# A change to a kernel

A Trainium2 kernel in raw Bass. Each change is traced through the code before it is run; then its result is given, and at the end why.

## The inputs

From the reference program:

~~~python
D_MODEL = 1024
BATCH = 1
SEQ = 256
DEPTH = 2
N_Q_HEADS = 8
N_KV_HEADS = 2
HEAD_DIM = 128
Q_GROUP = N_Q_HEADS // N_KV_HEADS
ATTN_WIDTH = N_Q_HEADS * HEAD_DIM
KV_WIDTH = N_KV_HEADS * HEAD_DIM
ROPE_AXIS_DIM = HEAD_DIM // 2
ROPE_THETA = 10000.0
GRID_W = 64
Q_BLOCK = 128
LRU_WIDTH = D_MODEL
LRU_BLOCKS = 8
LRU_BLOCK_W = LRU_WIDTH // LRU_BLOCKS
CONV_WIDTH = 4
CONV_PAD_LEFT = 2
CONV_PAD_RIGHT = 1
LRU_C = 8.0
N_BRANCHES = 2
IN_WIDTH = ATTN_WIDTH + 2 * KV_WIDTH + 2 * LRU_WIDTH + N_BRANCHES * D_MODEL
D_FF = 2816
N_EXPERTS = 8
TOP_K = 2
EXPERT_FF = 3584
N_DENSE = (DEPTH + 1) // 2
N_MOE = DEPTH // 2
N_MOD = 6
NORM_EPS = 1e-6
MEM_LEN = 256
MLA_HEADS = 6
MLA_NOPE = 64
MLA_ROPE = 32
MLA_V = 64
MLA_Q_RANK = 256
MLA_KV_RANK = 128
DIFF_HEADS = 6
DIFF_HD = 32
MOBA_HEADS = 4
MOBA_HD = 64
MOBA_BLOCK = 256
MOBA_TOPK = 3
MOBA_Q_CHUNK = 32
CROSS_HEADS = 4
CROSS_HD = D_MODEL // CROSS_HEADS
D_FF_2 = 4 * D_MODEL
EPS = 1e-6
NEG = -1e30
C_Q = MLA_Q_RANK
def setup_inputs(seed=0):
    out = dict(first_inputs(seed))
    for name, value in second_inputs(seed + 1).items():
        if name != "x":
            out[name + "_2"] = value
    return out
def setup_inputs(seed=0):
    import zlib
    import numpy as np
    out = dict(_drawn_inputs(seed))
    spreads = {}
    factors = {'q_norm_gain': 7.28,
     'k_norm_gain': 8.0,
     'lru_b_a': 8.0,
     'lru_b_x': 7.102,
     'router_b': 5.774,
     'attn_norm_2': 3.421,
     'mla_q_norm_2': 8.0,
     'mla_kv_norm_2': 8.0,
     'diff_lambda_q1_2': 3.888,
     'diff_lambda_k1_2': 8.0,
     'diff_sub_norm_2': 5.497,
     'cross_norm_2': 8.0,
     'mem_norm_2': 8.0,
     'final_norm_2': 2.878}
    for name, (base, spread) in spreads.items():
        noise = np.random.default_rng([zlib.crc32(name.encode()), seed]).standard_normal(out[name].shape)
        drawn = base * np.exp(spread * noise) if base else spread * noise
        out[name] = __import__('jax').numpy.asarray(drawn.astype(out[name].dtype))
    for name, factor in factors.items():
        out[name] = (out[name] * factor).astype(out[name].dtype)
    return out
~~~

## The kernel

This version passes the check below. Parts that the changes do not touch are left out, as marked.

~~~python
from contextlib import ExitStack
import math
import numpy as np
import concourse.bass as bass
from concourse import mybir
F32 = mybir.dt.float32
F32R = mybir.dt.float32r
I32 = mybir.dt.int32
ACT = mybir.ActivationFunctionType
ALU = mybir.AluOpType
X = mybir.AxisListType.X
P = 128
T = 256
TT = T // P
D = 1024
# ... lines 16 to 24 left out
FF, EXPERTS, EFF = 2816, 8, 3584
# ... lines 26 to 28 left out
EXTRA = TOP_K * T // (P + 1)
TURNS = EXPERTS + EXTRA
# ... lines 31 to 45 left out
RING_A, RING_B, RING_MIX = 5, 7, 4
GROUPS = EFF // 512
# ... lines 48 to 104 left out
    (name, c), half = MIX_ITEMS[n // 2], n % 2
# ... lines 106 to 110 left out
def ffn_steps():
    steps = []
    for j in range(FT + 2):
        if j < FT:
            steps.append(("in", j))
        if j >= 3 and j % 2:
            steps.append(("out", (j - 3) // 2))
    return steps
def expert_slots():
    order = []
    for g in range(GROUPS):
        order += [("gate", g), ("up", g)]
        if g:
            order.append(("down", g - 1))
    return order + [("down", GROUPS - 1)]
def expert_events():
# ... lines 127 to 134 stand in the diff
            events.append(("turn", GROUPS - 1))
        if (what, g, half) == ("down", TURN_AT - 1, 1):
            events.append(("back",))
    return events
def head_and_tail():
    events = expert_events()
    cut = events.index(("piece", 3 * 2 * GROUPS - 5, "up", GROUPS - 1, 1)) + 1
    return events[:cut], events[cut:]
def piece_key(what, g, half):
    return ("moe_" + what if half else "moe_" + what + "_first", g)
# ... lines 145 to 147 left out
def fill_at(s):
    if s < 6:
        return s // 2 + 1, s % 2, 2
    if s in VALUE_STEPS:
        i = VALUE_STEPS.index(s)
# ... lines 153 to 160 left out
class Tiles:
    def __init__(self):
        self.value, self.who, self.nth, self.bank, self.rotation = {}, {}, {}, {}, []
# ... lines 164 to 291 left out
    def experts(self):
# ... lines 293 to 295 left out
        for e in range(TURNS):
# ... lines 297 to 301 left out
        for half in range(2):
            self.add(("no_gather", half), "acc")
        self.expert_part(tail, TURNS - 1)
        for i in range(2 * TT):
            self.add(("last_scatter", i), "dve")
    def expert_part(self, events, e):
        for kind, *at in events:
# ... lines 309 to 317 stand in the diff
                self.add(("back", e), "acc")
    def transposes(self, name, l):
# ... lines 320 to 336 left out
    def add(self, key, who):
        self.value[key] = len(self.value) + 1
        self.who[key] = who
        if who != "acc":
            self.bank[key] = len(self.rotation)
            self.rotation.append(key)
            self.count[who] += 1
            self.nth[key] = self.count[who]
# ... lines 345 to 413 left out
        self.first_half, self.slot, self.ready, self.before = [], [], [], []
# ... lines 415 to 441 left out
        self.at = {key: n for n, key in enumerate(self.items)}
# ... lines 443 to 448 left out
        for half in range(2):
            self.add((name, l, c, half), mix_done_key(l, MIX_AT[name, c] + half))
    def add(self, key, last_read):
        self.items.append(key)
        self.last_read.append(last_read)
# ... lines 454 to 457 left out
    grid_w, theta, half = 64, 10000.0, HD // 4
# ... lines 459 to 465 left out
    half = ROPE // 2
    f = np.float32
    return np.power(f(10000.0), -np.arange(half, dtype=f) / f(half)).astype(f).reshape(1, half)
def program(nc, I, out):
    plan, stream = Tiles(), Stream()
    with ExitStack() as ctx:
        sems = {}
        def sem(name):
            if name not in sems:
                sems[name] = ctx.enter_context(nc.semaphore(name))
            return sems[name]
# ... lines 477 to 480 left out
        assert arena_cols % (4 * HALF_LINE) == HALF_LINE
        ring_mem = ctx.enter_context(nc.sbuf_tensor("ring", [P, RING_A, SLOT], F32))
# ... lines 483 to 489 stand in the diff
            def cut(self, *shape):
                n = int(np.prod(shape))
                v = arena[:, self.pos:self.pos + n]
                self.pos += n
                assert self.pos <= self.end, "the arena is full"
                if len(shape) == 1:
                    return v
                names = "abcd"[:len(shape)]
                return v.rearrange(f"p ({' '.join(names)}) -> p {' '.join(names)}",
                                   **dict(zip(names, shape)))
# ... lines 500 to 566 left out
        mix_hi_early, mix_hi_late = rounded("mix_hi_early", sg_at, 2048), rounded("mix_hi_late", pp_at + HALF_LINE, 2048)
        hT_hi, hT_lo = rounded("hT_hi", sg_at + 2048 + 3 * HALF_LINE, KD, T), rounded("hT_lo", TT * D, KD, T)
        merged_hi, merged_lo = rounded("merged_hi", sg_at + 2048 + 3 * HALF_LINE, KD, T), rounded("merged_lo", TT * D, KD, T)
        attn_hi, attn_lo = rounded("attn_hi", lru_at + SLOT + KD * T, KD, T), rounded("attn_lo", qT_at, KD, T)
        lru_hi = rounded("lru_hi", lru_at + SLOT, KD, T)
        lru_lo = rounded("lru_lo", gx_at, KD, T)
        mod_row = Region(TT * D, KD * T).cut(4, 512)
        tmp1 = Region(xc_at + D, D).cut(2, 512)
        blank = Region(gx_at, D).cut(D)
# ... lines 576 to 579 left out
        hidden_split_moe = rounded("hidden_split_moe", free_at + 2 * HALF_LINE, 2, 512)
        xn_moe = expert.cut(TT, D)
        rows_moe = xn_moe[:, 0]
        to_slots = Region(rope1_at, TT * P).cut(TT, P)
        to_tokens_at = expert.pos
        to_tokens = expert.cut(T)
# ... lines 586 to 599 stand in the diff
        weights_hi = rounded("weights_hi", hi_at + HALF_LINE, HI_BUFFERS, 2048)
        ring_rest = nc.alloc_sbuf_tensor_at("ring_rest", [P, RING_A, SLOT], F32R,
                                            offset=ring_offset)
        late_rest = rounded("late_rest", late_at, 2, SLOT)
        xg_hi, xg_lo = rounded("xg_hi", TT * D, KD, P), rounded("xg_lo", TT * D + KD * P, KD, P)
        xg = Region(TT * D + KD * P, KD * P).cut(KD, P)
        before_me, all_ones = (Region(y_at + i * P, P).cut(P) for i in range(2))
        gain_row = Region(TT * D, D).cut(D)
        rpp = Region(y_at + 2 * TT * P, 512)
        rw = rpp.cut(KD, EXPERTS)
        rb = rpp.cut(EXPERTS)
        comb = Region(small_at, 22).cut(TT, TURNS)
        place = Region(small_at + 22, 24).cut(TT, TURNS + 1)
# ... lines 613 to 621 left out
        row_sum, row_index = rpp.cut(2 * TT), rsm_at.cut(2 * TT).bitcast(I32)
# ... lines 623 to 710 left out
        ready = [sem(f"slot{h // 2}_{h % 2}_landed") for h in range(2 * RING_B)]
        pe_done = sem("pe_done")
        emptied = {"act": sem("act_emptied"), "dve": sem("dve_emptied")}
        acc_emptied = sem("acc_emptied")
# ... lines 715 to 718 left out
        def bank(key):
            return ps[:, 4 + plan.bank[key] % 4, :]
        def acc(t, c):
            return ps[:, 2 * t + c, :]
        def wait_emptied(eng, key):
            eng.wait_ge(emptied[plan.who[key]], plan.nth[key])
# ... lines 725 to 822 left out
        def step_at(key_of, e, back=0):
            return (value[key_of(1)] - (1 + back) * turn_steps) + e * turn_steps
# ... lines 825 to 830 left out
        def piece_slot(p):
            what, g, half = moe_pieces[p]
            return stream.at["moe", what, 0, g]
        def piece_cols(mem, p):
            what, g, half = moe_pieces[p]
# ... lines 836 to 882 left out
        def _(sp):
            for t in range(TT):
                sp.dma_start(x[:, t], I["x"][0, t * P:(t + 1) * P, :]).then_inc(sem(f"x_landed_{t}"), 16)
            def load(n):
                if stream.items[n][0] == "hold":
                    return
                if stream.before[n]:
                    sp.wait_ge(pe_done, max(value[stream.last_read[b]] for b in stream.before[n]))
                for dst, src in source(stream.items[n]):
                    sp.dma_start(dst, src).then_inc(ready[stream.first_half[n]], 16)
            for n in range(stream.before_experts):
                load(n)
            per_turn = 3 * GROUPS
            slot_per_turn = 16 * per_turn // RING_B
            def load_turn(turn, expert, first):
                for i in range(per_turn):
                    n = stream.before_experts + i
                    s = stream.slot[n]
                    if not first:
                        before = stream.last_read[stream.before[n + per_turn][-1]]
# ... lines 903 to 911 stand in the diff
                        sp.wait_ge(sem("lru_dir_done"), 2 * L)
                        sp.wait_ge(sem("xn_ready"), 3 * 2 * L)
                    what, g = expert_slots()[i]
                    dst, src = expert_source(what, expert, g, slot_mem(s))
                    sp.dma_start(dst, src).then_inc(ready[2 * s], 16)
            def skip_turn(e):
                for n in range(stream.before_experts + per_turn - RING_B, stream.before_experts + per_turn):
# ... lines 919 to 924 stand in the diff
            extra = extra_turns(sp)
            with sp.Fori(EXPERTS, TURNS) as e:
                with sp.If(extra - e > -EXPERTS):
                    load_turn(e, expert_of_turn(sp, e), False)
                with sp.Else():
                    skip_turn(e)
            sp.wait_ge(pe_done, value["moe_up", TURNS - 1, GROUPS - 1])
            sp.dma_start(gain_row, I["final_gain"].rearrange("(o n) -> o n", o=1).partition_broadcast(P))\
                .then_inc(sem("final_gain_landed"), 16)
            for n in range(stream.before_experts + TURNS * per_turn, len(stream.items)):
                load(n)
            for t in range(TT):
                sp.wait_ge(sem("out_ready"), t + 1)
                sp.dma_start(out[0, t * P:(t + 1) * P, :], x[:, t]).then_inc(sem("out_stored"), 16)
            sp.wait_ge(sem("out_stored"), 16 * TT)
        @block.gpsimd
        def _(pool):
# ... lines 942 to 946 left out
            def load(dst, src, name):
                pool.dma_start(dst, src).then_inc(sem(name), 16)
# ... lines 949 to 957 left out
            for i, name in enumerate(("rope_cos", "rope_sin")):
                load(rope1[:, i], I[name].rearrange("(t p) f -> p t f", p=P), "rope1_landed")
            for l in range(L):
                if l:
                    pool.wait_ge(sem("x_part_ready"), 4 * 2)
                load(gains1[:, 0], wide(I["q_norm_gain"][l]), "gains_landed")
                load(gains1[:, 1], wide(I["k_norm_gain"][l]), "gains_landed")
                for i, v in enumerate((2, 5)):
                    load(gb[0:1, i], I["b_mod"][l:l + 1, v * D:(v + 1) * D], "gates_landed")
                if l == 0:
                    pool.wait_ge(pe_done, value["yl", 0, 3])
# ... lines 969 to 974 stand in the diff
            pool.iota(slot_index.bitcast(I32), pattern=[[1, P]], base=0, channel_multiplier=0)\
                .then_inc(sem("route_constants"), 1)
            pool.memset(all_ones, 1.0).then_inc(sem("route_constants"), 1)
# ... lines 978 to 988 stand in the diff
            load(posk_i, I["positions_2"].partition_broadcast(P), "setup2_landed")
            for t in range(TT):
                load(posq_i[:, t:t + 1], I["positions_2"][:, t * P:(t + 1) * P].rearrange("o p -> p o"),
                     "setup2_landed")
            load(inv_freq, I["inv_freq"].partition_broadcast(P), "setup2_landed")
            for l in range(L):
                for i, name in enumerate(("diff_lambda_q1_2", "diff_lambda_k1_2",
                                          "diff_lambda_q2_2", "diff_lambda_k2_2")):
                    load(lams[:, l, i], wide(I[name][l]), "setup2_landed")
# ... lines 998 to 1008 left out
            load(gain_row2, wide(I["final_norm_2"]), "final_norm_landed")
        @block.tensor
        def _(pe):
            freed_seen = {}
            def open_bank(key):
                n = plan.bank[key]
                if n >= 4:
                    before = plan.rotation[n - 4]
                    who, nth = plan.who[before], plan.nth[before]
                    if freed_seen.get(who, 0) < nth:
                        pe.wait_ge(emptied[who], nth)
# ... lines 1020 to 1039 left out
            def turn(name, l, src, sem_name, before):
# ... lines 1041 to 1118 left out
            def mix_out(l, act):
                if acc_uses[0]:
                    pe.wait_ge(acc_emptied, acc_uses[0])
# ... lines 1122 to 1178 left out
            def product_acc_2(l, n, act, order, split):
                pe.wait_ge(acc_emptied, acc_uses[0])
# ... lines 1181 to 1322 left out
            for l in range(L):
                if l:
                    keep_busy(open_bank(("tr1", l, 0)), 8)
                    turn("tr1", l, xn, "xn_ready", 3 * 2 * l)
                    pe.wait_ge(acc_emptied, acc_uses[0])
# ... lines 1328 to 1383 left out
                pe.wait_ge(acc_emptied, acc_uses[0])
                keep_busy(acc(0, 0), 3 if l else 12)
                hT_ready("tr2", l)
                def down(w, act, m, first, last):
# ... lines 1388 to 1392 left out
                if l == 0:
                    for n, (kind, j) in enumerate(steps_ffn):
# ... lines 1395 to 1407 left out
                        else:
                            if j == 0:
                                pe.wait_ge(acc_emptied, acc_uses[0])
# ... lines 1411 to 1450 left out
            def open_at(key_of, e):
                before = plan.rotation[plan.bank[key_of(1)] - 4]
                who = plan.who[before]
                pe.wait_ge(emptied[who], (plan.nth[before] - turn_empties[who]) + e * turn_empties[who])
                return bank(key_of(1))
            def scatter(b, t, c, y_part):
                hot = to_tokens_hot[:, t * P:(t + 1) * P]
                pe.matmul(b, hot, y_part, start=True, stop=False)
                done(pe.matmul(b, hot, y_lo[:, c], start=False, stop=True))
# ... lines 1460 to 1468 left out
            def expert_part(events, e, back=0):
# ... lines 1470 to 1482 left out
                def down(p, g):
                    half = moe_pieces[p][2]
                    pe.wait_ge(sem("moe_rest_ready"), of_turn_at(p + 1, n_pieces, e, back))
                    if g == 0 and half == 0:
                        pe.wait_ge(acc_emptied, base_acc + 1 + e)
                    if g < GROUPS - 1:
                        if half == 0:
                            pe.wait_ge(sem("hidden_moe_ready"), of_turn_at(g + 1, GROUPS + 1, e, back))
                    else:
                        pe.wait_ge(sem("hidden_moe_ready"), of_turn_at(g + 1 + half, GROUPS + 1, e, back))
                    hi = weights_hi[:, p % HI_BUFFERS].rearrange("p (m n) -> p m n", m=2)
                    lo = piece_cols(rest_mem(stream.slot[piece_slot(p)]), p).rearrange("p (m n) -> p m n", m=2)
                    for m in range(2):
                        at = (2 * half + m) * P
                        for q, (w, sx) in enumerate([(hi, 0), (lo, 0), (hi, 1)]):
                            for c in range(2):
                                mm = pe.matmul(acc(0, c), hidden_split_moe[:, sx, at:at + P],
                                               w[:, m, c * 512:(c + 1) * 512],
                                               start=(g == 0 and half == 0 and m == 0 and q == 0),
                                               stop=(g == GROUPS - 1 and half == 1 and m == 1 and q == 2))
                    done(mm)
                for kind, *at in events:
                    if kind == "piece":
                        p, what, g, half = at
                        if what == "down":
                            down(p, g)
                        else:
# ... lines 1510 to 1522 stand in the diff
                        for m in range(4):
                            mm = pe.transpose(acc(1, 1)[:, m * P:(m + 1) * P], hidden_moe[:, m * P:(m + 1) * P], ident)
                        done(mm)
                    else:
                        pe.wait_ge(sem("weighted_ready"), 1 + e)
                        for t in range(TT):
                            mm = pe.transpose(acc(1, 0)[:, t * P:(t + 1) * P], weighted[:, t], ident)
                        done(mm)
            def expert_turn(e):
                pe.wait_ge(sem("slot_rows_landed"), 16 * e)
                for half in range(2):
                    b = open_at(lambda i: ("gather", i, half), e)
                    for i in range(4):
                        k = 4 * half + i
                        mm = pe.transpose(b[:, i * P:(i + 1) * P], rows_moe[:, k * P:(k + 1) * P], ident)
# ... lines 1538 to 1540 left out
            def skipped(e):
                pe.wait_ge(pe_done, (value["moe_up", 0, GROUPS - 1] - turn_steps) + e * turn_steps)
                pe.sem_inc(pe_done, turn_steps)
# ... lines 1544 to 1547 left out
            for j in range(4):
                wait_emptied(pe, plan.rotation[plan.bank["first_gather", 0] + 1 - j])
# ... lines 1550 to 1552 left out
            pe.wait_ge(pe_done, value["moe_up", TURNS - 1, GROUPS - 1])
            pe.sem_inc(pe_done, 2)
            expert_part(moe_tail, TURNS, 1)
            freed_seen["dve"] = plan.nth["moe_up", TURNS - 1, 0]
            freed_seen["act"] = plan.nth["moe_gate", TURNS - 1, 0]
            keep_busy(open_bank(("last_scatter", 0)), 8)
# ... lines 1559 to 1565 stand in the diff
            for l in range(L):
                if l == 0:
                    keep_busy(open_bank(("tr3", l, 0)), 20)
                turn("tr3", l, xn2, "xn2_ready", 3 * 3 * l)
# ... lines 1570 to 1585 left out
                turn("trm", l, mem_nat, "mem_normed", 0)
# ... lines 1587 to 1612 left out
                pe.wait_ge(acc_emptied, acc_uses[0])
# ... lines 1614 to 1675 left out
                pe.wait_ge(acc_emptied, acc_uses[0])
# ... lines 1677 to 1718 left out
        def _(act):
# ... lines 1720 to 1725 left out
            def empty(ins, key):
                taken[0] += 1
                assert plan.who[key] == "act" and plan.nth[key] == taken[0], key
                ins.then_inc(emptied["act"], 1)
# ... lines 1730 to 1781 left out
            def copy_memory(l, step):
                key = memory_steps(l)[step]
                act.wait_ge(pe_done, value[key])
                if key[0] == "ck":
                    dst = ckT[:, 2 * key[2]:2 * key[2] + 2].rearrange("p i n -> p (i n)")
                else:
                    dst = cv[:, key[3], 0:512]
                f(dst, ps[:, step % 4, :], ACT.Copy).then_inc(sem("memory_copied"), 1)
# ... lines 1790 to 1832 left out
            def load(dst, src, name):
                act.dma_start(dst, src).then_inc(sem(name), 16)
# ... lines 1835 to 1870 left out
            for l in range(L):
# ... lines 1872 to 1915 left out
                act.wait_ge(emptied["act"], taken[0])
# ... lines 1917 to 1932 left out
                act.wait_ge(emptied["act"], taken[0])
# ... lines 1934 to 1938 left out
                def lru_gates(d):
# ... lines 1940 to 1947 left out
                    act.wait_ge(emptied["act"], taken[0])
# ... lines 1949 to 1970 left out
                    f(merged_hi[:, 2 * j:2 * j + 2], hT[:, 2 * j:2 * j + 2], ACT.Copy)\
                        .then_inc(sem("merged_rounded"), 1)
# ... lines 1973 to 1979 stand in the diff
                lru_gates(0)
                act.wait_ge(sem("xc_ready"), KD * (l + 1))
# ... lines 1982 to 2043 left out
                def round_hidden(j):
                    act.wait_ge(emptied["dve"], plan.nth["ffn", j])
# ... lines 2046 to 2054 left out
                else:
# ... lines 2056 to 2067 left out
                    for n, (kind, j) in enumerate(steps_ffn):
                        if n + 2 < len(steps_ffn):
                            round_weights(n + 2)
                        if kind == "in":
                            b = full(act, ("ffn", j))
                            if j >= 4:
                                act.wait_ge(emptied["dve"], plan.nth["ffn", j - 4])
# ... lines 2075 to 2077 left out
                            if j == FT - 1:
                                round_hidden(j)
# ... lines 2080 to 2087 stand in the diff
                for k in range(4):
                    ins = f(xg[:, k], b[:, k * P:(k + 1) * P], ACT.Identity,
                            scale=scale[:, k:k + 1], bias=shift[:, k:k + 1])
                ins.then_inc(emptied["act"], 1)
# ... lines 2092 to 2102 left out
            def round_last_hidden(e, half):
                if half == 0:
                    act.wait_ge(pe_done, step_at(lambda i: ("moe_T", i, GROUPS - 1), e, 1))
                else:
                    act.wait_ge(pe_done, step_at(lambda i: ("moe_down", i, GROUPS - 2), e, 1))
                    act.wait_ge(sem("hidden_moe_ready"), of_turn_at(GROUPS, GROUPS + 1, e, 1))
                f(hidden_split_moe[:, 0, half * 256:half * 256 + 256], acc(1, 1)[:, half * 256:half * 256 + 256],
                  ACT.Copy).then_inc(sem("hidden_moe_rounded"), 1)
            def expert_head(e):
                for kind, *at in moe_head:
                    if kind == "piece":
                        p, what, g, half = at
                        if (what, half) == ("gate", 1):
                            act.wait_ge(pe_done, step_at(lambda i: ("moe_gate", i, g), e))
                            if g:
                                act.wait_ge(emptied["dve"], nth_at(lambda i: ("moe_up", i, g - 1), e))
# ... lines 2119 to 2128 stand in the diff
                    else:
                        act.wait_ge(pe_done, step_at(lambda i: ("back", i), e))
                        f(to_tokens, acc(1, 0)[:, 0:T], ACT.Copy, accum_out=slot_weight)\
                            .then_inc(sem("to_tokens_ready"), 1)
            def expert_turn(e):
                round_weights_of(0, e)
                evict_tokens(bank(("gather", 1, 0)), step_at(lambda i: ("gather", i, 0), e))
                act.wait_ge(emptied["act"], nth_at(lambda i: ("gather", i, 0), e))
                round_tokens(0)
                round_weights_of(1, e)
                act.wait_ge(emptied["dve"], nth_at(lambda i: ("gather", i, 1), e))
                round_tokens(1)
                round_last_hidden(e, 0)
                round_weights_of(2, e)
# ... lines 2143 to 2149 stand in the diff
                act.wait_ge(emptied["act"], (plan.nth["moe_gate", 0, GROUPS - 1] - n) + e * n)
                act.sem_inc(emptied["act"], n)
                act.wait_ge(sem("hidden_moe_rounded"), e * (GROUPS + 1) - 2)
# ... lines 2153 to 2159 stand in the diff
            evict_tokens(bank(("first_gather", 0)), value["first_gather", 0])
            act.wait_ge(emptied["act"], plan.nth["first_gather", 0])
            round_tokens(0)
            act.wait_ge(emptied["dve"], plan.nth["first_gather", 1])
# ... lines 2164 to 2170 stand in the diff
            for half in range(2):
                round_last_hidden(TURNS, half)
            for n in range(2):
# ... lines 2174 to 2180 stand in the diff
                f(gained_junk[:, 2 * t], x[:, t], ACT.Square, accum_out=st[:, 8 + t:9 + t]).then_inc(sem("x_squared"), 1)
                act.wait_ge(sem("x_gained"), t + 1)
# ... lines 2183 to 2187 left out
            for l in range(L):
# ... lines 2189 to 2199 left out
                act.wait_ge(emptied["act"], taken[0])
# ... lines 2201 to 2318 left out
        def _(dve):
# ... lines 2320 to 2325 left out
            def empty(ins, key):
                taken[0] += 1
                assert plan.who[key] == "dve" and plan.nth[key] == taken[0], (key, taken[0])
                ins.then_inc(emptied["dve"], 1)
            def tt(o, a, b, op):
                return dve.tensor_tensor(o, a, b, op)
# ... lines 2332 to 2340 left out
            def norm_tile(t, src, dst, name):
                inverse_deviation(t)
                for a, z in ((0, D),) if t == 0 else ((0, 512), (512, D)):
                    ts(dst[:, t, a:z], src[:, t, a:z], rstd[:, t:t + 1], ALU.mult).then_inc(sem(name), 1)
# ... lines 2345 to 2358 left out
            def add_branch(order, step, gate, tmp, before_last, after):
                base = parts_added[0]
                parts_added[0] += len(order)
                for i, (t, c) in enumerate(order):
# ... lines 2363 to 2365 left out
                    xs, added = x[:, t, c * 512:(c + 1) * 512], acc(t, c)
# ... lines 2367 to 2371 left out
                    tt(xs, xs, added, ALU.add).then_inc(sem("x_part_ready"), 1)
                after()
                dve.wait_ge(sem("x_part_ready"), base + len(order))
                dve.sem_inc(acc_emptied, 1)
# ... lines 2376 to 2381 left out
            def attention(units, b, l):
                n = len(units)
                probs = probs1 if b == 1 else probs2
                for s in range(n + 3):
                    if s < n:
                        kind, h = units[s]
                        for half in range(2 if kind == "diff" else 1):
# ... lines 2389 to 2391 left out
                            if b == 2:
# ... lines 2393 to 2401 left out
                                dve.wait_ge(emptied["dve"], taken[0])
# ... lines 2403 to 2405 left out
                    if 0 <= s - 1 < n:
                        kind, h = units[s - 1]
                        halves = 2 if kind == "diff" else 1
                        for half in range(halves):
# ... lines 2410 to 2413 left out
                            else:
                                dve.wait_ge(emptied["act"], plan.nth[key])
# ... lines 2416 to 2430 left out
                    if 0 <= s - 2 < n and (b != 2 or s >= n):
# ... lines 2432 to 2435 left out
                        dst = (probsT1 if b == 1 else probsT2)[plan.unit[b, l, u] % 2]
# ... lines 2437 to 2460 left out
                    if b == 2 and s == DIFF_H + 3:
                        dve.wait_ge(emptied["dve"], taken[0])
# ... lines 2463 to 2532 left out
            for l in range(L):
# ... lines 2534 to 2648 left out
                for j in range(5):
                    b = full(dve, ("trq", l, j))
                    dst = qT[:, 2 * j:2 * j + 2] if j < 4 else kT
# ... lines 2652 to 2660 left out
                dve.sem_inc(sem("forward_read"), 1)
# ... lines 2662 to 2664 left out
                dve.sem_inc(sem("lru_dir_done"), 1)
                dve.sem_inc(sem("lru_out_ready"), 1)
# ... lines 2667 to 2680 left out
                for c in range(2):
                    rest_of_piece(29 + 2 * c)
                    for j in range(2 * c, 2 * c + 2):
# ... lines 2684 to 2686 left out
                        dve.wait_ge(emptied["dve"], taken[0])
# ... lines 2688 to 2696 left out
                dve.sem_inc(sem("merged"), 1)
# ... lines 2698 to 2750 left out
            dve.wait_ge(emptied["dve"], taken[0])
# ... lines 2752 to 2781 left out
            dve.wait_ge(emptied["dve"], taken[0])
# ... lines 2783 to 2787 left out
            def tokens_hot(e):
                dve.wait_ge(sem("to_tokens_ready"), 1 + e)
                ts(to_tokens_hot[:, :], to_tokens, 0.0, ALU.is_gt).then_inc(sem("to_tokens_hot_ready"), 1)
# ... lines 2791 to 2796 left out
            def rest_of_routing():
# ... lines 2798 to 2810 left out
                for t in range(TT):
                    dve.tensor_copy(comb[:, t, EXPERTS:TURNS], of_turn_sum[:, TT + t])
                    ins = ts(place[:, t, EXPERTS:TURNS], of_turn_sum[:, t], float(P + 1), ALU.subtract)
# ... lines 2814 to 2826 left out
                ts(row_index, row_sum, 1.0, ALU.mult).then_inc(sem("row_index_ready"), 1)
                dve.wait_ge(sem("row_index_ready"), 1)
            scale, shift = modc[:, 1, 3 * KD:4 * KD], modc[:, 1, 2 * KD:3 * KD]
            def gated_y(before):
                dve.wait_ge(pe_done, before)
# ... lines 2832 to 2839 stand in the diff
                def rest(half):
                    dve.wait_ge(sem("xg_rounded"), (half + 1) + e * 2)
# ... lines 2842 to 2848 left out
                ins.then_inc(emptied["dve"], 1)
# ... lines 2850 to 2855 left out
                   weights_hi[:, p % HI_BUFFERS].bitcast(F32), ALU.subtract).then_inc(sem("moe_rest_ready"), 1)
            def rest_of_hidden(nth, a, z, e, back=0):
# ... lines 2858 to 2865 stand in the diff
                    if kind == "piece":
                        p, what, g, half = at
                        if (what, half) == ("up", 1):
                            dve.wait_ge(pe_done, step_at(lambda i: ("moe_up", i, g), e))
                            dve.wait_ge(emptied["act"], nth_at(lambda i: ("moe_gate", i, g), e))
                            tt(hidden_moe, silu_moe, bank(("moe_up", 0, g)), ALU.mult).then_inc(emptied["dve"], 1)
                            if g == TURN_AT - 2:
                                dve.wait_ge(sem("to_slots_ready"), 1 + e)
                                for t in range(TT):
                                    ins = ts(weighted[:, t], to_slots[:, t], comb[:, t, bass.ds(e, 1)], ALU.mult)
                                ins.then_inc(sem("weighted_ready"), 1)
                                dve.wait_ge(sem("weighted_ready"), 1 + e)
# ... lines 2878 to 2891 stand in the diff
                        tokens_hot(e + 1)
            def expert_turn(e):
                rest_of_weights_of(0, e)
                rest_of_tokens(bank(("gather", 1, 1)), step_at(lambda i: ("gather", i, 1), e), e)
                rest_of_hidden(GROUPS, 0, 256, e, 1)
                rest_of_weights_of(1, e)
# ... lines 2898 to 2906 stand in the diff
                dve.wait_ge(emptied["dve"], (plan.nth["moe_up", 0, GROUPS - 1] - n) + e * n)
                dve.sem_inc(emptied["dve"], n)
                dve.sem_inc(sem("moe_rest_ready"), n_pieces)
# ... lines 2910 to 2927 stand in the diff
            rest_of_hidden(GROUPS + 1, 256, 512, TURNS, 1)
# ... lines 2929 to 2938 stand in the diff
                    xs = x[:, t, c * 512:(c + 1) * 512]
                    empty(tt(xs, xs, b, ALU.add), ("last_scatter", 2 * t + c))
                dve.wait_ge(emptied["dve"], taken[0])
# ... lines 2942 to 2952 left out
            dve.sem_inc(sem("x_final"), 1)
# ... lines 2954 to 2993 left out
            for l in range(L):
# ... lines 2995 to 3034 left out
                dve.wait_ge(emptied["dve"], taken[0])
# ... lines 3036 to 3048 left out
                dve.sem_inc(sem("mla_assembled"), 1)
# ... lines 3050 to 3068 left out
                dve.sem_inc(emptied["dve"], 2)
# ... lines 3070 to 3144 left out
~~~

## The check

Each version is built for the chip and then run in the instruction-level simulator with its race detector on. The run must end, and the outputs must be finite and agree with the reference within bounds. A version can fail by a data race, a semaphore race, a deadlock, NaN or inf, wrong values, a read of memory that it has not written, or a refusal by the build. The simulator fills memory that was never written with NaN and refuses most reads of bytes that still belong to an earlier tile. The race detector takes semaphore waits and drains, with what follows from them, as order. Queue order serves between TensorE's matmuls and transposes, except in the row-tile case below; on another engine it does not order a compute instruction's write after an earlier compute instruction's read, whatever the distance. It also counts as data races, when nothing orders them, two engines on one PSUM bank and 32-partition quadrant, reads included; two matmuls from different row tiles of one tiling mode into one bank and quadrant; and two Pool instructions in which different Q7 cores both read or both write the same 16 partitions, the cores being counted from each operand's start partition. A wait on an engine's compute instruction covers its earlier compute instructions. Most reads of SBUF or PSUM bytes last written under another tensor's name are refused, padding included.

## Change 1, to the kernel above

~~~diff
--- before.py
+++ after.py
@@ -127,8 +127,6 @@
     events, pieces = [], [(what, g, half) for what, g in expert_slots() for half in range(2)]
     for p, (what, g, half) in enumerate(pieces):
         events.append(("piece", p, what, g, half))
-        if what == "up" and half and g < 2:
-            events.append(("scatter", g))
         if (what, half) == ("gate", 1) and g:
             events.append(("turn", g - 1))
         if (what, g, half) == ("down", GROUPS - 2, 0):
@@ -309,9 +307,6 @@
             if kind == "piece":
                 name, g = piece_key(*at[1:])
                 self.add((name, e, g), {"moe_gate": "act", "moe_up": "dve"}.get(name, "acc"))
-            elif kind == "scatter":
-                for t in range(TT):
-                    self.add(("scatter", e, at[0], t), "dve")
             elif kind == "turn":
                 self.add(("moe_T", e, at[0]), "acc")
             else:
@@ -483,7 +478,9 @@
         def rounded(name, at, *shape):
             return nc.alloc_sbuf_tensor_at(name, [P, *shape], F32R, offset=arena_offset + 4 * at)
         ps = ctx.enter_context(nc.psum_tensor("ps", [P, 8, 512], F32))
-        slot_rows = nc.dram_tensor("slot_rows", (TURNS * P, D), F32).ap()
+        slot_rows, y_rows = (nc.dram_tensor(name, (TURNS * P, D), F32).ap() for name in ("slot_rows", "y_rows"))
+        def rows_of_turn(table, e):
+            return table.rearrange("(e p) d -> e p d", p=P)[bass.ds(e, 1)].rearrange("e p d -> p (e d)")
         class Region:
             def __init__(self, start, size):
                 self.pos, self.end = start, start + size
@@ -586,14 +583,14 @@
         slot_index = expert.cut(P)
         y_at = expert.pos
         y_slots = expert.cut(D)
-        weighted = Region(y_at, TT * P).cut(TT, P)
         y_hi_at = expert.pos
+        weighted = Region(y_hi_at, TT * P).cut(TT, P)
         expert.cut(512)
         route_at = expert.pos
         silu_moe, hidden_moe = expert.cut(512), expert.cut(512)
         hi_at = expert.pos
         expert.cut(HI_BUFFERS * 2048 + HALF_LINE)
-        y_hi, y_lo = rounded("y_hi", y_hi_at, 512), rounded("y_lo", y_at, 2, 512)
+        y_lo = rounded("y_lo", y_at, 2, 512)
         last_y_hi = rounded("last_y_hi", route_at, 2, 512)
         to_tokens_hot = rounded("to_tokens_hot", to_tokens_at, T)
         slot_weight = sums[:, 0, 0:1]
@@ -903,9 +900,10 @@
                         sp.wait_ge(pe_done, (value[before] - turn_steps) + turn * turn_steps)
                         if i == 0:
                             sp.wait_ge(sem("rows_scattered"), 16 * 2 * TT)
-                            rows_of_turn = slot_rows.rearrange("(e p) d -> e p d", p=P)[bass.ds(turn, 1)]
-                            sp.dma_start(rows_moe, rows_of_turn.rearrange("e p d -> p (e d)"))\
+                            sp.dma_start(rows_moe, rows_of_turn(slot_rows, turn))\
                                 .then_inc(sem("slot_rows_landed"), 16)
+                        if i == RING_B + expert_slots().index(("down", 0)):
+                            sp.dma_start(rows_of_turn(y_rows, turn - 1), y_slots).then_inc(sem("y_stored"), 16)
                     elif stream.before[n]:
                         sp.wait_ge(pe_done, max(value[stream.last_read[b]] for b in stream.before[n]))
                     else:
@@ -919,6 +917,8 @@
                     s = stream.slot[n]
                     sp.wait_ge(ready[2 * s], (stream.ready[n] - slot_per_turn) + e * slot_per_turn)
                     sp.sem_inc(ready[2 * s], slot_per_turn)
+                sp.sem_inc(sem("y_stored"), 16)
+            sp.sem_inc(sem("y_stored"), 16)
             load_turn(0, 0, True)
             with sp.Fori(1, EXPERTS) as e:
                 load_turn(e, e, False)
@@ -969,6 +969,7 @@
                     link(pool.memset(blank, 0.0))
                     for e in range(TURNS):
                         load(slot_rows[e * P:(e + 1) * P, :], blank, "slot_rows_blank")
+                        load(y_rows[e * P:(e + 1) * P, :], blank, "slot_rows_blank")
             pool.wait_ge(sem("merged"), L)
             load(rw, I["router_w"][0].rearrange("(k p) e -> p k e", p=P), "router_landed")
             load(rb, wide(I["router_b"][0]), "router_landed")
@@ -978,11 +979,17 @@
             pool.wait_ge(sem("route_constants"), 2)
             pool.affine_select(out=before_me, in_=all_ones, compare_op=ALU.is_gt, fill=0.0, base=0,
                                pattern=[[1, P]], channel_multiplier=-1).then_inc(sem("route_constants"), 1)
-            pool.wait_ge(sem("slot_rows_blank"), 16 * TURNS)
+            pool.wait_ge(sem("slot_rows_blank"), 32 * TURNS)
             pool.wait_ge(sem("row_index_ready"), 1)
             for n in range(2 * TT):
                 pool.indirect_dma_start(slot_rows, bass.IndirectOffsetOnAxis(row_index[:, n:n + 1], 0),
                                         xn_moe[:, n % TT], None).then_inc(sem("rows_scattered"), 16)
+            pool.wait_ge(sem("y_stored"), 16 * TURNS)
+            for n in range(2 * TT):
+                if n >= TT:
+                    pool.wait_ge(sem("y_added"), n - TT + 1)
+                pool.indirect_dma_start(xn_moe[:, n % TT], None, y_rows,
+                                        bass.IndirectOffsetOnAxis(row_index[:, n:n + 1], 0)).then_inc(sem("y_back"), 16)
             pool.wait_ge(pe_done, value["moe_down", TURNS - 1, GROUPS - 1])
             load(mem_nat, I["mem_2"][0].rearrange("(t p) d -> p t d", p=P), "mem_landed")
             pool.wait_ge(emptied["dve"], plan.nth["last_scatter", 2 * TT - 1])
@@ -1510,13 +1517,6 @@
                             if half == 0:
                                 b = open_at(lambda i: ("moe_" + what, i, g), e)
                             project(b, p, g)
-                    elif kind == "scatter":
-                        c = at[0]
-                        if c == 0:
-                            pe.wait_ge(sem("to_tokens_hot_ready"), 1 + e)
-                        pe.wait_ge(sem("y_split_ready"), (c + 1) + e * 2)
-                        for t in range(TT):
-                            scatter(open_at(lambda i: ("scatter", i, c, t), e), t, c, y_hi[:, :])
                     elif kind == "turn":
                         g = at[0]
                         pe.wait_ge(emptied["dve"], nth_at(lambda i: ("moe_up", i, g), e, back))
@@ -1559,7 +1559,7 @@
             pe.wait_ge(sem("to_tokens_hot_ready"), 1 + TURNS)
             for i in range(2 * TT):
                 if i < 2:
-                    pe.wait_ge(sem("y_split_ready"), 2 * TURNS + i + 1)
+                    pe.wait_ge(sem("y_split_ready"), i + 1)
                 scatter(open_bank(("last_scatter", i)), i // 2, i % 2, last_y_hi[:, i % 2])
             pe.wait_ge(acc_emptied, base_acc + 1 + TURNS)
             acc_uses[0] += TURNS + 1
@@ -1973,7 +1973,7 @@
                 g0, sg0, ya0, yl0 = (MIX_AT[name, 0] for name in ("gx", "sg", "ya", "yl"))
                 round_piece(g0 + 3)
                 if l:
-                    act.wait_ge(sem("slot_rows_blank"), 16 * TURNS)
+                    act.wait_ge(sem("slot_rows_blank"), 32 * TURNS)
                 gelu(0)
                 gelu(1)
                 modulation(l, 5)
@@ -2080,8 +2080,8 @@
             act.wait_ge(sem("top_gap"), 1)
             f(gap[:, 4:8], gap[:, 0:4], ACT.Sigmoid).then_inc(sem("top_weights"), 1)
             scale, shift = modc[:, 1, 3 * KD:4 * KD], modc[:, 1, 2 * KD:3 * KD]
-            def round_y(c, dst, e):
-                act.wait_ge(sem("y_gated"), (c + 1) + e * 2)
+            def round_y(c, dst):
+                act.wait_ge(sem("y_gated"), 2 * (TURNS - 1) + c + 1)
                 f(dst, y_slots[:, c * 512:(c + 1) * 512], ACT.Copy).then_inc(sem("y_rounded"), 1)
             def evict_tokens(b, gathered):
                 act.wait_ge(pe_done, gathered)
@@ -2119,10 +2119,6 @@
                             f(silu_moe, bank(("moe_gate", 0, g)), ACT.Silu).then_inc(emptied["act"], 1)
                         if p + HI_BUFFERS < n_pieces:
                             round_weights_of(p + HI_BUFFERS, e)
-                    elif kind == "scatter":
-                        if at[0] == 0:
-                            act.wait_ge(pe_done, step_at(lambda i: ("scatter", i, 0, TT - 1), e))
-                            round_y(1, y_hi[:, :], e)
                     elif kind == "turn":
                         act.wait_ge(pe_done, step_at(lambda i: ("moe_T", i, at[0]), e))
                         f(hidden_split_moe[:, 0, :], acc(1, 1), ACT.Copy).then_inc(sem("hidden_moe_rounded"), 1)
@@ -2143,7 +2139,6 @@
                 round_last_hidden(e, 1)
                 for p in range(3, HI_BUFFERS):
                     round_weights_of(p, e)
-                round_y(0, y_hi[:, :], e)
                 expert_head(e)
             def skipped(e):
                 n = turn_empties["act"]
@@ -2153,7 +2148,6 @@
                 act.sem_inc(sem("hidden_moe_rounded"), GROUPS + 1)
                 act.sem_inc(sem("moe_rounded"), n_pieces)
                 act.sem_inc(sem("to_tokens_ready"), 1)
-                act.sem_inc(sem("y_rounded"), 2)
             taken[0] += 1
             for p in range(2):
                 round_weights_of(p, 0)
@@ -2164,7 +2158,6 @@
             round_tokens(1)
             for p in range(2, 5):
                 round_weights_of(p, 0)
-            round_y(0, y_hi[:, :], 0)
             round_weights_of(5, 0)
             expert_head(0)
             over_turns(act, expert_turn, skipped)
@@ -2174,7 +2167,7 @@
                 round_2(0, n)
             taken[0] += TURNS * turn_empties["act"] - 1
             for c in range(2):
-                round_y(c, last_y_hi[:, c], TURNS)
+                round_y(c, last_y_hi[:, c])
             f(st[:, 2 * TT + 2:2 * TT + 3], eps, ACT.Sqrt)
             for t in range(TT):
                 wait_emptied(act, ("last_scatter", 2 * t + 1))
@@ -2832,8 +2825,8 @@
                 for c in range(2):
                     stt(y_slots[:, c * 512:(c + 1) * 512], acc(0, c), slot_weight,
                         gb[:, 1, c * 512:(c + 1) * 512], ALU.mult, ALU.mult).then_inc(sem("y_gated"), 1)
-            def rest_of_y(c, rounded_part, e):
-                dve.wait_ge(sem("y_rounded"), (c + 1) + e * 2)
+            def rest_of_y(c, rounded_part):
+                dve.wait_ge(sem("y_rounded"), c + 1)
                 tt(y_lo[:, c], y_slots[:, c * 512:(c + 1) * 512], rounded_part.bitcast(F32), ALU.subtract)\
                     .then_inc(sem("y_split_ready"), 1)
             def rest_of_tokens(b, gathered, e):
@@ -2858,8 +2851,8 @@
                 dve.wait_ge(sem("hidden_moe_rounded"), of_turn_at(nth, GROUPS + 1, e, back))
                 tt(hidden_split_moe[:, 1, a:z], acc(1, 1)[:, a:z], hidden_split_moe[:, 0, a:z].bitcast(F32),
                    ALU.subtract).then_inc(sem("hidden_moe_ready"), 1)
-            def first_half_of_y(e):
-                rest_of_y(0, y_hi[:, :], e)
+            def outputs_taken(e):
+                dve.wait_ge(sem("y_gated"), 2 * e)
                 dve.sem_inc(acc_emptied, 1)
             def expert_head(e):
                 for kind, *at in moe_head:
@@ -2878,14 +2871,6 @@
                                 find_slots(e + 1)
                         if p + HI_BUFFERS - 1 < n_pieces:
                             rest_of_weights_of(p + HI_BUFFERS - 1, e)
-                        if (what, g, half) == ("gate", 1, 0):
-                            rest_of_y(1, y_hi[:, :], e)
-                    elif kind == "scatter":
-                        c = at[0]
-                        for t in range(TT):
-                            dve.wait_ge(pe_done, step_at(lambda n: ("scatter", n, c, t), e))
-                            xs = x[:, t, c * 512:(c + 1) * 512]
-                            tt(xs, xs, bank(("scatter", 0, c, t)), ALU.add).then_inc(emptied["dve"], 1)
                     elif kind == "turn":
                         rest_of_hidden(at[0] + 1, 0, 512, e)
                     else:
@@ -2898,9 +2883,10 @@
                 rest_of_hidden(GROUPS + 1, 256, 512, e, 1)
                 for p in range(2, 4):
                     rest_of_weights_of(p, e)
+                dve.wait_ge(sem("y_stored"), e * 16)
                 gated_y(step_at(lambda i: ("moe_down", i, GROUPS - 1), e, 1))
                 rest_of_weights_of(4, e)
-                first_half_of_y(e)
+                outputs_taken(e)
                 expert_head(e)
             def skipped(e):
                 n = turn_empties["dve"]
@@ -2910,18 +2896,16 @@
                 dve.sem_inc(sem("hidden_moe_ready"), GROUPS + 1)
                 dve.sem_inc(acc_emptied, 1)
                 dve.sem_inc(sem("to_tokens_hot_ready"), 1)
-                for name in ("y_gated", "y_split_ready"):
-                    dve.sem_inc(sem(name), 2)
+                dve.sem_inc(sem("y_gated"), 2)
             taken[0] += 1
             for p in range(2):
                 rest_of_weights_of(p, 0)
             rest_of_tokens(bank(("first_gather", 1)), value["first_gather", 1], 0)
             for p in range(2, 4):
                 rest_of_weights_of(p, 0)
+            dve.sem_inc(acc_emptied, 1)
             rest_of_routing()
-            gated_y(step_at(lambda i: ("moe_down", i, GROUPS - 1), 0, 1))
             rest_of_weights_of(4, 0)
-            first_half_of_y(0)
             expert_head(0)
             over_turns(dve, expert_turn, skipped)
             rest_of_hidden(GROUPS, 0, 256, TURNS, 1)
@@ -2929,10 +2913,18 @@
             for n in range(2):
                 rest_2(0, n)
             taken[0] += TURNS * turn_empties["dve"] - 1
+            def add_stored(c):
+                for t in range(TT):
+                    dve.wait_ge(sem("y_back"), 16 * (TT * c + t + 1))
+                    tt(x[:, t], x[:, t], xn_moe[:, t], ALU.add).then_inc(sem("y_added"), 1)
+            add_stored(0)
+            dve.wait_ge(sem("y_stored"), 16 * TURNS)
             gated_y(value["moe_down", TURNS - 1, GROUPS - 1])
             for c in range(2):
-                rest_of_y(c, last_y_hi[:, c], TURNS)
+                rest_of_y(c, last_y_hi[:, c])
             dve.sem_inc(acc_emptied, 1)
+            add_stored(1)
+            dve.wait_ge(sem("y_added"), 2 * TT)
             for t in range(TT):
                 for c in range(2):
                     b = full(dve, ("last_scatter", 2 * t + c))
~~~

### Trace

1. The diff, in order.
   - `expert_events`: the two `("scatter", g)` events per turn go.
   - `Tiles.expert_part`: the 2*TT = 4 rotating scatter keys per turn go.
   - Memory: DRAM `y_rows` (TURNS*P by D) and helper `rows_of_turn` are added. `weighted` moves from `y_at` to `y_hi_at`, and `y_hi` is dropped.
   - SP: a store of `y_slots` into `y_rows` at one load index per turn, counted on `y_stored`. A `sem_inc` of 16 is added at the start and in each skipped turn.
   - Pool: blanking of `y_rows`, a doubled count on `slot_rows_blank`, and four indirect gathers into `xn_moe` on `y_back`, paced by `y_added`.
   - PE: the scatter branch goes, and the last `y_split_ready` wait becomes `i + 1`.
   - ACT: `round_y` only at the end; its skip increment goes.
   - DVE: turn 0 has no `gated_y`, `outputs_taken` replaces the split, and `add_stored` is added.

2. Bank rotation. TURNS = 8 + 512//129 = 11 and GROUPS = 7. One turn had 2 gathers + 7 gates + 7 ups + 4 scatters = 20 rotating keys; now it has 16. Both are multiples of four, so `bank(("gather", 1, 0))` still names one bank for every turn. `head_and_tail` cuts at a piece key whose p counts only pieces. The definition of `turn_empties` is left out; the printed uses stay symbolic.

3. Is `y_slots` written before SP stores it? `expert_slots()` begins gate0, up0, gate1, up1, down0, so the index is 4 and the store sits at i = 11 of 21. The item seven back is down0. For turn 1 SP waits for `moe_down` group 0 of turn 1. PE's first down waits `acc_emptied, base_acc + 1 + e`, whose increment follows `dve.wait_ge(sem("y_gated"), 2 * e)`. At e = 1 that means two increments, both from turn 1's `gated_y`. The same holds at e = 5 (10) and e = 10 (20). The store reads finished data.

4. Can DVE overwrite `y_slots` while a store still reads it? DVE waits `y_stored >= e * 16`. At e = 1 the initial 16 meets it. At e = 5 the initial 16 and the stores of turns 1 to 4 give 80 = 5*16. At the end 16 + 10*16 = 176 = 16*TURNS, counting skip increments. A store in turn e cannot start before DVE passes this wait, so only one is in flight. The remaining waits, on 176, need every increment. This closes.

5. Which rows hold data? Turn t stores into rows of t-1. The condition `extra - e > -EXPERTS` makes the executed turns a prefix. The last executed turn is never stored; its rows stay blank and `last_scatter` adds it from `to_tokens_hot`. Nothing is added twice. Blanking: 2 loads by 11 turns by 16 = 352 = 32*TURNS. Pool waits for that before its scatters, and SP's wait on `rows_scattered` precedes every store.

6. Waits removed with PE's scatter: `to_tokens_hot_ready, 1 + e` used to order DVE's in-place read of `to_tokens` before ACT's next write. DVE's later instruction that increments `weighted_ready` stands after it; PE waits `weighted_ready, 1 + e` before "back", and ACT waits for "back". A wait on an engine's compute instruction covers its earlier compute instructions, so the order survives. `weighted` takes 256 of the 512 columns at `y_hi_at` and no longer overlies `y_slots`.

7. Final counts: `y_gated` is 20 before the end; `round_y` waits 21 and 22. `y_rounded` and `y_split_ready` count 1 and 2. Turn 0's plain `acc_emptied` increment replaces the one in `first_half_of_y(0)`. These agree.

8. Pool gathers into `xn_moe`. Is the earlier reader of `rows_moe` done? The last real store follows `moe_down` of its turn, which stands after PE's row transposes, and the wait for 176 needs that store. This closes. The place of `row_index` (`rsm_at`) and of `mem_nat` is in lines left out, so whether they collide with the longer lives of `row_index` and `xn_moe` is undecided here.

9. Does `y_back` tell which gather landed? Pool runs n = 0: no `y_added` wait, gather into `xn_moe[:, 0]`, +16. n = 1: again `n >= TT` is false, so gather into `xn_moe[:, 1]`, +16, goes out right behind. DVE at c = 0, t = 0 waits `16 * (TT * c + t + 1)` = 16, then reads `xn_moe[:, 0]`. Two DMAs in flight share that semaphore. The Trainium skill's DMA page says that each engine posts its own +1, that the engines finish independently, and that a wait for DMA k's count can pass because DMA k+1's early completions fill it. So 16 can be reached with, say, nine from gather 0 and seven from gather 1, or wholly from gather 1.

10. Does the shared Pool queue rescue it? The same page says two DMAs through the same engine are not ordered in their writes, and nothing orders DMAs across the 16 engines. No wait stands between n = 0 and n = 1. Elsewhere `rows_scattered` is awaited at its total of 64, and `x_landed_{t}` has one semaphore per tile. The question does not close.

11. The second pair: gather 2 waits `y_added >= 1`, gather 3 waits `y_added >= 2`. Once `y_back >= 32` passes and DVE adds t = 1, gather 3 may go out while gather 2 is in flight. DVE's wait for 48 can then be met by increments of gather 3. The same fault stands there.

12. The remaining order on `x`: at c = 1, DVE waits behind gathers that Pool issues after `y_added`, and `y_added >= 4` precedes the last scatter's adds. Intended values are right if each gather has landed. The gathers' argument order fits out, out offset, in, in offset.

13. Weighing: the turn structure, the store, the blanking and the bank rotation hold. The waits at 16 and 48 on `y_back` are open to increments of either of two unordered DMAs, and no order closes this on any schedule. The stale read of `xn_moe[:, t]` is its consequence, so the semaphore fault should be reported first. The remaining doubt is whether the detector takes the two gathers of one Pool queue as ordered. The forecast is a semaphore race on `y_back`.

Verdict before the run: it fails with a semaphore race (chance of passing: 23 in 100).

### Result

The version failed with a semaphore race.

~~~text
SemaphoreRace: DVE (I-19220) waits for semaphore $140 y_back >= 16, which can be met by Pool (I-989) (incremented it to 16) and also by Pool (I-992) (incremented it to 32): on hardware the wait may pass after either.
~~~

## Trying a fix

Steps 9 and 11 found this: the wait `y_back >= 16` (DVE I-19220) can be met by Pool I-989 or I-992, the first two gathers. The second pair at 48 slips likewise. Each in-flight buffer `xn_moe[:, t]` needs its own semaphore, counted per `c`.

~~~diff
--- before.py
+++ after.py
@@ -990,5 +990,5 @@
                     pool.wait_ge(sem("y_added"), n - TT + 1)
                 pool.indirect_dma_start(xn_moe[:, n % TT], None, y_rows,
-                                        bass.IndirectOffsetOnAxis(row_index[:, n:n + 1], 0)).then_inc(sem("y_back"), 16)
+                                        bass.IndirectOffsetOnAxis(row_index[:, n:n + 1], 0)).then_inc(sem(f"y_back_{n % TT}"), 16)
             pool.wait_ge(pe_done, value["moe_down", TURNS - 1, GROUPS - 1])
             load(mem_nat, I["mem_2"][0].rearrange("(t p) d -> p t d", p=P), "mem_landed")
@@ -2916,5 +2916,5 @@
             def add_stored(c):
                 for t in range(TT):
-                    dve.wait_ge(sem("y_back"), 16 * (TT * c + t + 1))
+                    dve.wait_ge(sem(f"y_back_{t}"), 16 * (c + 1))
                     tt(x[:, t], x[:, t], xn_moe[:, t], ALU.add).then_inc(sem("y_added"), 1)
             add_stored(0)
~~~

Each semaphore now counts gathers n = t and n = t + TT. The later one waits `y_added >= t + 1`, which follows the wait for 16, so only the intended gather can meet each wait. One more semaphore is used. The remaining risk is a hidden overlap: `mem_nat` or reused `row_index` bytes, placed in left-out lines, may collide with the late gathers. A pass is more likely than not. Chance of passing: 66 in 100.

The patched version passed the check.

The run confirms that one semaphore for each tile of `xn_moe` closes the open waits on the gathers, though the patched version was not run on a chip. The patch cures the fault and keeps the wait for each tile, so adding one tile may still overlap the other's gather. It gives up no part of the change and costs one more semaphore. The forecast's doubt about `mem_nat` and `row_index` rests on left-out lines; the check found no collision.

## Why change 1 failed

The deciding rule is on the Trainium skill's DMA page: engines finish independently, each posts its own increment, and two DMAs in flight on one semaphore can fill each other's count. Between DMAs, an increment outside the count is safe only if it is ordered after the wait or after the counted increments.

Before the change no gather fed these adds: DVE took the products from PSUM after waiting on `pe_done`. A chip could be harmed too, by adding old `xn_moe` bytes into `x`.

The trace in hindsight. The forecast was right. Steps 9 and 10 decided it: two unguarded gathers, one `y_back` and a wait that either could meet.

Step 9 goes too far in one phrase, "or wholly from gather 1". By the Trainium skill's DMA page, an increment lands after every earlier write from its engine. If both gathers use the same engines and one queue, gather 0's increment on an engine lands before gather 1's. The mixed count that the step also gives is enough.

Step 11's second pair, with the wait for 48, is not in the message. In the patched version its waits ask for 32 on a semaphore of their own tile.

Steps 11 and 13 miss a third open wait, the one for 32. Gather 2 waits only for `y_added >= 1`, so it can be in flight beside gather 1 while DVE waits for 32, and its increments can fill that count. The patch closes this wait too: gather 2 counts on `y_back_0`, and DVE then waits on `y_back_1`.

Step 13's doubt, whether the detector takes one Pool queue as ordered, is settled: it does not take the two gathers' completions as ordered.

Step 8 left `row_index` and `mem_nat` open because their lines are left out; the patched version ran without a collision under this check. Step 2 left `turn_empties` unseen.

To carry over. When a change makes several DMAs share one semaphore, check at each wait which of them can already have been issued. Either the wait asks for the total of all of those, or the DMAs that it does not count are issued only after the counted ones have landed, or each buffer in flight gets its own semaphore, since a partial count does not show which DMA landed.
